# A change to a kernel

A Trainium2 kernel in raw Bass. Each change is traced through the code before it is run; then its result is given, and at the end why.

## The inputs

From the reference program:

~~~python
D_MODEL = 1024
BATCH = 1
SEQ = 512
DEPTH = 2
HEAD_DIM = 64
N_GROUPS = D_MODEL // HEAD_DIM
N_MEM_HEADS = 4
N_MIX_HEADS = N_GROUPS - N_MEM_HEADS
D_MIX = N_MIX_HEADS * HEAD_DIM
D_MEM = N_MEM_HEADS * HEAD_DIM
CHUNK = 128
Q_BLOCK = 128
N_MEM_TOKENS = 256
D_FF = 4 * D_MODEL
N_A_LAYERS = DEPTH - DEPTH // 2
N_B_LAYERS = DEPTH // 2
DN_ALPHA = (2 * DEPTH) ** 0.25
DN_BETA = (8 * DEPTH) ** -0.25
LN_EPS = 1e-5
kernel_name = "yoco_gmlp_fox_memory_hybrid"
_drawn_inputs = setup_inputs
def setup_inputs(seed: int = 0) -> dict:
    key = jax.random.key(seed)
    ks = jax.random.split(key, 20)
    f32 = jnp.float32
    d = D_MODEL
    nrm = lambda k, shp: jax.random.normal(k, shp, f32)
    x = nrm(ks[0], (BATCH, SEQ, d))
    mem = nrm(ks[1], (BATCH, N_MEM_TOKENS, d))
    a_w_in = nrm(ks[2], (N_A_LAYERS, d, 2 * D_MIX + D_MEM)) * d ** -0.5
    a_sgu_ln_g = 1.0 + 0.02 * nrm(ks[3], (N_A_LAYERS, D_MIX))
    a_sgu_ln_b = 0.02 * nrm(ks[4], (N_A_LAYERS, D_MIX))
    a_w_s = nrm(ks[5], (N_A_LAYERS, N_MIX_HEADS, CHUNK, CHUNK)) * (0.5 * CHUNK ** -0.5)
    a_b_s = 1.0 + 0.02 * nrm(ks[6], (N_A_LAYERS, N_MIX_HEADS, CHUNK))
    kv_wk = nrm(ks[7], (d, D_MIX)) * d ** -0.5
    kv_wv = nrm(ks[8], (d, D_MIX)) * d ** -0.5 * DN_BETA
    kv_wf = nrm(ks[9], (d, N_MIX_HEADS)) * d ** -0.5
    kv_w = jnp.concatenate([kv_wk, kv_wv, kv_wf], axis=-1)
    kv_b_f = jnp.linspace(1.0, 6.0, N_MIX_HEADS, dtype=f32) + 0.01 * nrm(ks[10], (N_MIX_HEADS,))
    b_w_q = nrm(ks[11], (N_B_LAYERS, d, D_MIX + D_MEM)) * d ** -0.5
    mk = nrm(ks[12], (DEPTH, d, D_MEM)) * d ** -0.5
    mv = nrm(ks[13], (DEPTH, d, D_MEM)) * d ** -0.5 * DN_BETA
    mem_w_kv = jnp.concatenate([mk, mv], axis=-1)
    w_o = nrm(ks[14], (DEPTH, D_MIX + D_MEM, d)) * (D_MIX + D_MEM) ** -0.5 * DN_BETA
    ln_g = 1.0 + 0.02 * nrm(ks[15], (DEPTH, 2, d))
    ln_b = 0.02 * nrm(ks[16], (DEPTH, 2, d))
    w_up = nrm(ks[17], (DEPTH, d, D_FF)) * d ** -0.5
    w_down = nrm(ks[18], (DEPTH, D_FF, d)) * D_FF ** -0.5 * DN_BETA
    return {"x": x, "mem": mem, "a_w_in": a_w_in, "a_sgu_ln_g": a_sgu_ln_g,
            "a_sgu_ln_b": a_sgu_ln_b, "a_w_s": a_w_s, "a_b_s": a_b_s,
            "kv_w": kv_w, "kv_b_f": kv_b_f, "b_w_q": b_w_q, "mem_w_kv": mem_w_kv,
            "w_o": w_o, "ln_g": ln_g, "ln_b": ln_b, "w_up": w_up, "w_down": w_down}
def setup_inputs(seed=0):
    import zlib
    import numpy as np
    out = dict(_drawn_inputs(seed))
    spreads = {}
    factors = {'mem': 4.469, 'a_sgu_ln_g': 28.711, 'a_sgu_ln_b': 29.714, 'a_b_s': 8.0, 'mem_w_kv': 3.627}
    for name, (base, spread) in spreads.items():
        noise = np.random.default_rng([zlib.crc32(name.encode()), seed]).standard_normal(out[name].shape)
        drawn = base * np.exp(spread * noise) if base else spread * noise
        out[name] = __import__('jax').numpy.asarray(drawn.astype(out[name].dtype))
    for name, factor in factors.items():
        out[name] = (out[name] * factor).astype(out[name].dtype)
    return out
~~~

## The kernel

This version passes the check below. Parts that the changes do not touch are left out, as marked.

~~~python
from contextlib import ExitStack
import concourse.bass as bass
from concourse import mybir
from concourse.alu_op_type import AluOpType as ALU
ACT = mybir.ActivationFunctionType
AX = mybir.AxisListType
F32 = mybir.dt.float32
F32R = mybir.dt.float32r
P = 128
HALF = P // 2
MASKED = -1.0e37
LN_EPS = 1e-5
class Pos:
    def __init__(self, base, trip=None, step=0):
        self.base, self.trip, self.step = base, trip, step
    def at(self, off=0, mul=1):
        n = self.base * mul + off
        return n if self.trip is None else self.trip * (self.step * mul) + n
    def half(self, off=0):
        n = (self.base + off) // 2
        return n if self.trip is None else self.trip * (self.step // 2) + n
    def plus(self, off):
        return Pos(self.base + off, self.trip, self.step)
    def times(self, mul, off=0):
        return Pos(self.base * mul + off, self.trip, self.step * mul)
    @property
    def slot(self):
        return self.base % 2
def wait(engine, semaphore, value):
    if not (isinstance(value, int) and value <= 0):
        engine.wait_ge(semaphore, value)
def trunk_kernel(nc, x, mem, a_w_in, a_sgu_ln_g, a_sgu_ln_b, a_w_s, a_b_s, kv_w, kv_b_f, b_w_q,
                 mem_w_kv, w_o, ln_g, ln_b, norms, w_up, w_down, out):
    _, T, D = out.shape
    M = mem.shape[2]
    KT = D // P
    TT = T // P
    MT = M // P
    HEADS = a_w_s.shape[1]
    PAIRS = HEADS // 2
    DMIX = HEADS * HALF
    MEMPAIRS = (D - DMIX) // P
# ... lines 43 to 45 left out
    ALPHA = float(2 * w_up.shape[0]) ** 0.25
# ... lines 47 to 49 left out
    B_AQ = G_AQ = 4
# ... lines 51 to 58 left out
    B_FOX, G_FOX = 96, 86
# ... lines 60 to 66 left out
    HT = T // 2
    STEP_A, STEP_B, STEP_FOX, STEP_LAST = 0, 2, 3, 8
# ... lines 69 to 75 stand in the diff
    H_MV = 16
    H_STEP = [0, 1]
    Q_MEM, Q_AQ, Q_BQ = [0, 4], 2, 6
    ctx = ExitStack()
    with ctx:
        def psum(name):
            return ctx.enter_context(nc.psum_tensor(name, [P, 512], F32))
        def sem(name):
            return ctx.enter_context(nc.semaphore(name))
        base = [(nc.sbuf_base + 63) // 64 * 64]
        def put(name, shape, dtype, offset=None):
            size = 4
            for n in shape[1:]:
                size *= n
            if offset is None:
                offset = base[0]
                base[0] += (size + 63) // 64 * 64
            assert offset + size <= nc.sbuf_usable_end, (name, offset + size)
            return nc.alloc_sbuf_tensor_at(name, shape, dtype, offset=offset)
        K1 = 1024
        X0 = base[0]
        x_hi = put("x_hi", [P, KT, T], F32R)
        x_lo = put("x_lo", [P, KT, T], F32R)
        w_hi = put("w_hi", [P, 2, KT, P], F32R)
        w_lo = put("w_lo", [P, 2, KT, P], F32R)
        x32 = put("x32", [P, KT, T], F32)
        w_raw = put("w_raw", [P, 2, KT, P], F32)
        mk_twice = put("mk_twice", [P, 2 * MEMPAIRS, M], F32R)
        mk_rest = put("mk_rest", [P, 2 * MEMPAIRS, M], F32R)
        mv_hi = put("mv_hi", [P, MT, MEMPAIRS * P], F32R)
# ... lines 106 to 115 stand in the diff
        inv_sum = put("inv_sum", [P, 16], F32)
        sgu_stats = put("sgu_stats", [P, TT, PAIRS // 2, 6], F32)
# ... lines 118 to 120 left out
        wf_raw = put("wf_raw", [P, KT, HEADS], F32)
        wf_hi = put("wf_hi", [P, KT, HEADS], F32R)
        wf_lo = put("wf_lo", [P, KT, HEADS], F32R)
        bf_row = put("bf_row", [P, HEADS], F32)
# ... lines 125 to 127 left out
        mix_hi = put("mix_hi", [P, KT, T], F32R, top)
        mix_lo = put("mix_lo", [P, KT, T], F32R, top + 16 * K1)
# ... lines 130 to 144 left out
        memt_hi = put("memt_hi", [P, KT, M], F32R, top)
        memt_lo = put("memt_lo", [P, KT, M], F32R, top + 8 * K1)
        mem_raw = put("mem_raw", [P, KT, M], F32, top + 16 * K1)
        open_hi = put("open_hi", [P, OPEN - 2, KT, P], F32R, A0)
        open_raw = put("open_raw", [P, OPEN - 2, KT, P], F32, A0 + 24 * K1)
        open_lo = put("open_lo", [P, OPEN - 2, KT, P], F32R, A0 + 40 * K1)
# ... lines 151 to 165 left out
        lf_hi = put("lf_hi", [P, TT, P], F32R, B0 + 22 * K1)
        lf_lo = put("lf_lo", [P, TT, P], F32R, B0 + 24 * K1)
# ... lines 168 to 170 left out
        f_neg = put("f_neg", [P, TT, HEADS], F32, B0 + 28 * K1 + 384)
        f_exp = put("f_exp", [P, TT, HEADS], F32, B0 + 28 * K1 + 576)
        f_ln = put("f_ln", [P, TT, HEADS], F32, B0 + 28 * K1 + 768)
        f_sp = put("f_sp", [P, TT, HEADS], F32, B0 + 28 * K1 + 960)
# ... lines 175 to 179 left out
        shift = put("shift", [P, T], F32, L0)
        shift_in = put("shift_in", [P, T], F32R, L0 + 2 * K1)
# ... lines 182 to 211 left out
        proj = [psum("proj0"), psum("proj1")]
        sc = [psum("sc0"), psum("sc1")]
        tr = [psum("tr0"), psum("tr1")]
        pv = [psum("pv0"), psum("pv1")]
# ... lines 216 to 218 left out
        w_hi_ready, w_split = sem("w_hi_ready"), sem("w_split")
        w_used = sem("w_used")
        part_done = sem("part_done")
        proj_free = [sem("proj_free0"), sem("proj_free1")]
        qk_hi = sem("qk_hi")
        fox_q_hi, fox_k_hi, k_copied = sem("fox_q_hi"), sem("fox_k_hi"), sem("k_copied")
        tr_done, tr_hi, tr_free = sem("tr_done"), sem("tr_hi"), sem("tr_free")
        x_hi_ready, x_ready = sem("x_hi_ready"), sem("x_ready")
# ... lines 227 to 229 left out
        open_landed = [sem(f"open_landed{c}") for c in range(1, OPEN)]
# ... lines 231 to 237 stand in the diff
        const_ready, const_r, ws_masked = sem("const_ready"), sem("const_r"), sem("ws_masked")
# ... lines 239 to 252 left out
        f_done, f_out, lf_zeroed, f_step, f_act, cum_done = sem("f_done"), sem("f_out"), sem("lf_zeroed"), sem("f_step"), sem("f_act"), sem("cum_done")
        relu_sq, h_hi_ready, h_ready = sem("relu_sq"), sem("h_hi_ready"), sem("h_ready")
        shift_ready, shift_done, shifted = sem("shift_ready"), sem("shift_done"), sem("shifted")
        shift_out, pre_shifted = sem("shift_out"), sem("pre_shifted")
# ... lines 257 to 273 left out
        def weights(b):
            if b.trip is None and 2 <= b.base < OPEN:
                return open_hi[:, b.base - 2], open_lo[:, b.base - 2]
            for units in (SPLIT_UNITS, AHEAD_UNITS):
                if b.trip is None and b.base in units:
                    n = units.index(b.base)
                    return split_hi[n][:, :, :], split_lo[n][:, :, :]
            if b.trip is None and b.base in LEAD_UNITS:
                return lead_hi[:, :, :], lead_lo[:, :, :]
            return w_hi[:, b.slot], w_lo[:, b.slot]
# ... lines 284 to 301 left out
        def part_g(n, h, j):
            return Pos(G_LN[n] + WHOLE[n] + h * (KT - WHOLE[n]) + j - WHOLE[n])
# ... lines 304 to 317 left out
        def fox(s):
            return STEP_FOX <= s.base <= STEP_LAST
        def double(s):
            return s.trip is None and s.base == STEP_B
# ... lines 322 to 331 left out
        def own_rows(head):
            return slice(head * HALF, (head + 1) * HALF)
        def other_rows(head):
            return own_rows(1 - head)
# ... lines 336 to 443 left out
        def _(pe):
            def products(target, terms, start=True, stop=True):
                for n, (lhs, rhs) in enumerate(terms):
                    last = pe.matmul(target, lhs, rhs, start=start and n == 0,
                                     stop=stop and n == len(terms) - 1)
                return last
            def block_terms(b, k, hi, lo):
# ... lines 451 to 457 stand in the diff
                    if n == 0:
                        pe.wait_ge(w_split, b.at(1))
                        if start:
                            wait(pe, proj_free[g.slot], g.half())
# ... lines 462 to 471 stand in the diff
                    if n == 0:
                        pe.wait_ge(w_split, b.at(1))
# ... lines 474 to 480 stand in the diff
                    last.then_inc(part_done, 1)
            def turned(bank, pieces):
                at = 0
                for piece in pieces:
                    rows, n = piece.shape[0], piece.shape[-1]
                    last = pe.transpose(bank[0:n, at:at + rows], piece, ident[0:rows, 0:rows])
                    at += rows
                return last
            def transposes(t, pieces):
                wait(pe, tr_free, t.at(-1))
                turned(tr[t.slot], pieces).then_inc(tr_done, 1)
            def first_projection():
                bank = proj[0][:, 0:M]
                for half in range(2):
                    tiles = range(half * KT // 2, (half + 1) * KT // 2)
# ... lines 496 to 500 left out
                    pe.wait_ge(w_split if half else first_lo, 1)
                    for k in tiles:
                        pe.matmul(bank, w_lo[:, 0, k], memt_hi[:, k], start=False, stop=False)
                    for k in tiles:
                        if k % 2 == 0:
                            pe.wait_ge(mem_split, k // 2 + 1)
                        last = pe.matmul(bank, w_hi[:, 0, k], memt_lo[:, k], start=False, stop=k == KT - 1)
                last.then_inc(w_used, 1)
            def memory_projection(layer, c, parts=(0, KT)):
                def ready(k):
                    if k % 2 == 0:
# ... lines 512 to 528 stand in the diff
                    pe.wait_ge(proj_free[g.slot], g.half(2))
                transposes(Pos(T_MV), [v_tmp[:, c, m * P:(m + 1) * P] for m in range(MT) for c in range(2)])
            def scores(s, u):
                head, i, n = u // TT, u % TT, keys(s, u) * P
                here = slice(i * P, (i + 1) * P)
                wait(pe, exp_done, s.at(u - 1, 8))
                bank = sc[u % 2]
                if fox(s):
                    c = step_kind(s).slot
                    if u == 0:
                        g = step_kind(s).times(3, G_FOX)
                        for q in (g, g.plus(1)):
                            pe.wait_ge(proj_free[q.slot], Pos(q.base, q.trip, q.step).half(2))
# ... lines 542 to 562 left out
            def turn(s, u):
                pe.wait_ge(probs_ready, s.at(u + 1, 8))
                tiles = [probs[:, u % 2, j * P:(j + 1) * P] for j in range(keys(s, u))]
# ... lines 566 to 587 left out
            def attend(s, head):
# ... lines 589 to 598 left out
                tiles = TT if fox(s) else MT
# ... lines 600 to 608 left out
            def turn_values(s, j):
                g = j.times(3, G_FOX + 2)
                pe.wait_ge(proj_free[g.slot], g.half(2))
                if double(s):
# ... lines 613 to 615 left out
                for t in range(TT):
                    last = pe.transpose(values_bank(s)[:, t * P:(t + 1) * P], v_tmp[:, g.slot, t * P:(t + 1) * P], ident[:, :])
# ... lines 618 to 624 stand in the diff
                        c = at[n] // KT
                        project(b.plus(c), g.plus(c), x_hi, x_lo, parts=(at[n] - c * KT, at[n + 1] - c * KT))
# ... lines 627 to 651 left out
            def project_two(b, g, n, between=None):
                blocks = (b, g), (b.plus(1), g.plus(1))
                def high(c, k, h):
                    (u, q), own = blocks[c], tokens(h)
                    wh, wl = weights(u)
# ... lines 657 to 686 left out
            out_order = [6, 7, 0, 1, 2, 3, 4, 5]
            def out_start(layer, c, n):
                def ready(n):
                    if layer:
                        pe.wait_ge(mix_ready, 2 * STEP_B + n + 1 if n < 2 else 2 * (STEP_FOX + n - 2) + 2)
# ... lines 692 to 695 left out
                project(Pos(B_WO[layer] + c), Pos(G_WO[layer] + c), mix_hi, mix_lo, order=out_order,
                        ready=ready, parts=(n, n + 1))
            def out_projection(layer):
# ... lines 699 to 708 stand in the diff
                part(4, 1, (0, 3))
                layer_sums(n, 0, False)
# ... lines 711 to 715 left out
            def shift_sum(n):
                pe.wait_ge(shift_ready, n + 1)
                products(sc[0][:, :], [(ones_r[:, :], shift_in[:, :])]).then_inc(shift_done, 1)
# ... lines 719 to 745 left out
            def row_terms(k, t, n):
                hi, lo = down_parts(k)
# ... lines 748 to 776 left out
            def feed_forward(layer):
                for half in range(2):
# ... lines 779 to 801 left out
                    def down(b, g, ready=False):
                        for c in range(2):
                            project(b.plus(c), g, h_hi[:, c * KT:(c + 1) * KT], h_lo[:, c * KT:(c + 1) * KT],
                                    ready=(lambda n: pe.wait_ge(h_ready, h0 + c * KT + n + 1)) if ready else None,
# ... lines 806 to 864 left out
            def cumulate():
                pe.wait_ge(f_act, 3)
                pe.wait_ge(f_step, 5)
                pe.wait_ge(tri_set, 2)
                pe.wait_ge(exp_done, 8 * STEP_B + 7)
                for t in range(TT):
                    span = tri_r[:, 0:T - t * P]
                    last = products(sc[0][:, t * P:T], [(lf_hi[:, t], span), (lf_lo[:, t], span)],
                                    t == 0, t == TT - 1)
# ... lines 874 to 882 stand in the diff
                if k in X_REST:
# ... lines 884 to 892 stand in the diff
            turn_z(PAIRS - 1)
            project(Pos(B_AU), Pos(G_AU), x_hi, x_lo, parts=(3, KT))
            project(Pos(B_AU + 1), Pos(G_AU + 1), x_hi, x_lo)
            for n in range(2, PAIRS):
                project(Pos(B_AU + n), Pos(G_AU + n), x_hi, x_lo)
# ... lines 898 to 931 left out
        def _(act):
            def prepare(b):
                if b.trip is None and b.base >= B_DN[1][1] + 2 * KT:
                    return
                act.wait_ge(*landed(b))
                wait(act, w_used, space(b))
                act.copy(weights(b)[0], raw(b)).then_inc(w_hi_ready, 1)
# ... lines 939 to 949 left out
            def halves(b, g, own, other=None, scale=1.0):
                act.wait_ge(w_used, b.at(1))
# ... lines 952 to 956 left out
                last.then_inc(qk_hi, 1)
            def plain(b, g, target, function=ACT.Copy):
                act.wait_ge(w_used, b.at(1))
                act.activation(target, proj[g.slot][:, 0:target.shape[-1]], function).then_inc(proj_free[g.slot], 1)
            def memory_hi(layer, n):
                pair = slice(2 * n, 2 * n + 2)
                act.wait_ge(mem2_landed if layer else mem_landed[n // 2], 16)
                act.copy(mem_hi[layer][:, pair], mem_in[layer][:, pair]).then_inc(mem_hi_ready, 1)
            def memory_projection(layer, c):
# ... lines 966 to 972 stand in the diff
                act.wait_ge(w_used, B_MEM[0][2 + m] + 1)
                act.copy(mv_hi[:, m], proj[G_MEM[0][2 + m] % 2][:, 0:M]).then_inc(mv_hi_ready, 1)
            def memory_values():
                turned_hi(Pos(T_MV), mv_hi[:, :, :], tr[T_MV % 2][:, :].rearrange("p (m c) -> p m c", m=MT))
            def memory_queries(b, g, c):
                halves(b, g, [qm[own_rows(head), 2 * c + head, :] for head in range(2)], scale=SCALE)
# ... lines 979 to 1006 left out
            def step_projection(s, b, g, c):
                if s.base < STEP_B:
                    wait(act, z_turned, g.base - G_AV - 1)
                plain(b, g, v_tmp[:, g.slot, :])
            def fox_head(b, g, c, head):
                j, rows = (g.base - G_FOX) // 3 % 2, own_rows(head)
                act.wait_ge(w_used, b.at(1))
                act.activation((qs, ks)[c][rows, j, head, :], proj[g.slot][rows, :], ACT.Copy,
                               scale=(SCALE, 1.0)[c]).then_inc((fox_q_hi, fox_k_hi)[c], 1)
            def pair_step(s, b=None, g=None, values=None, late=None):
                mixing = b is not None and s.base < STEP_B
                reading = b is not None and s.base >= STEP_B
# ... lines 1019 to 1025 stand in the diff
                    if ahead(s):
                        exponentials(s, u)
                    if u >= 2:
# ... lines 1029 to 1034 stand in the diff
                        for head in range(2):
                            fox_head(b, g, 0, head)
                    if reading and u in (5, 6):
                        fox_head(b.plus(1), g.plus(1), 1, u - 5)
# ... lines 1039 to 1041 left out
                if double(s):
                    act.wait_ge(cum_done, 1)
                    act.copy(cum[:, :], sc[0][:, :]).then_inc(f_act, 1)
# ... lines 1045 to 1084 left out
            def feed_forward(layer):
                for half in range(2):
# ... lines 1087 to 1096 left out
                    first = 2 if half else 4
# ... lines 1098 to 1171 left out
            def trunk_hi(tiles):
                for k in tiles:
                    act.wait_ge(x_landed[k // 2], 16)
                    act.copy(x_hi[:, k], x32[:, k]).then_inc(x_hi_ready, 1)
            for half in range(2):
# ... lines 1177 to 1180 left out
                act.wait_ge(first_landed[half], 16)
                act.copy(w_hi[:, 0, part], w_raw[:, 0, part]).then_inc(w_hi_ready if half else first_hi, 1)
# ... lines 1183 to 1190 stand in the diff
            prepare(Pos(B_AQ))
            natural_values(0)
            trunk_hi(range(4, KT))
            natural_values(1)
            prepare(Pos(B_AQ + 1))
            memory_queries(Pos(B_AQ), Pos(G_AQ), 0)
            prepare(Pos(B_AV))
            memory_queries(Pos(B_AQ + 1), Pos(G_AQ + 1), 1)
# ... lines 1199 to 1237 left out
            memory_projection(1, 1)
# ... lines 1239 to 1242 left out
            for c in range(MEMPAIRS):
                if c:
# ... lines 1245 to 1261 stand in the diff
                    pair_step(Pos(STEP_FOX + j, i, 2), Pos(B_FOX + 3 * (j + 1), i, 6),
                              Pos(G_FOX + 3 * (j + 1), i, 6), values=Pos(j + 1, i, 2))
            pair_step(Pos(7), Pos(B_FOX + 15), Pos(G_FOX + 15), values=Pos(5))
            pair_step(Pos(STEP_LAST), late=Pos(B_WO[1] + 1))
            out_projection(1)
            act.dma_start(g_out[:, :], ln_g[1, 1:2, :].broadcast_to([P, D])).then_inc(out_landed, 16)
            act.dma_start(b_out[:, :], ln_b[1, 1:2, :].broadcast_to([P, D])).then_inc(out_landed, 16)
# ... lines 1269 to 1272 left out
            for t in range(TT):
                act.wait_ge(y_step, 2 * t + 1)
                act.activation(y_root[:, t:t + 1], y_mv[:, t, 1:2], ACT.Sqrt, bias=eps[:, 0:1]).then_inc(y_rooted, 1)
# ... lines 1276 to 1278 left out
        def _(dve):
            def rest(target, whole, hi):
                return dve.tensor_tensor(target, whole, hi.bitcast(F32), ALU.subtract)
            def prepare(b):
                if b.trip is None and b.base >= B_DN[1][1] + 2 * KT:
                    return
                dve.wait_ge(w_hi_ready, b.at(1))
                hi, lo = weights(b)
                rest(lo, raw(b), hi).then_inc(w_split, 1)
            def prepare_row(k):
                b = Pos(B_DN[1][1] + k)
                hi, lo = down_parts(k)
# ... lines 1291 to 1351 left out
            def turned_probs(s, u):
                n, t = keys(s, u), tr_index(s, u)
                hi, lo = turned_places(s, u)
# ... lines 1355 to 1403 left out
            def cum_rows(pair):
                dve.wait_ge(f_step, 6)
# ... lines 1406 to 1410 left out
            def pair_step(s, b=None, g=None, values=None, late=None):
                mixing = b is not None and s.base < STEP_B
                reading = b is not None and s.base >= STEP_B
                if ahead(s):
                    row_max(s, 0)
                for u in range(8):
                    if not ahead(s):
                        row_max(s, u)
                    if mixing and u in (0, 3, 6):
# ... lines 1420 to 1425 stand in the diff
                        if u + 1 < 8:
# ... lines 1427 to 1432 left out
                    if mixing and u in (4, 7):
# ... lines 1434 to 1448 left out
                if double(s):
# ... lines 1450 to 1452 left out
                    last.then_inc(f_step, 1)
# ... lines 1454 to 1456 left out
                if values is not None:
                    dve.wait_ge(vt_hi, values.at(1))
                    rest(v_lo[:, values.slot], values_bank(s)[:, :].rearrange("p (t c) -> p t c", t=TT),
                         v_hi[:, values.slot]).then_inc(vt_ready, 1)
            def residual(n, b, g, j, first=True, target=None):
                tile = x32_tile(j)
                dve.wait_ge(w_used, b.at(1))
                dve.scalar_tensor_tensor(out=tile if target is None else target, in0=tile, scalar=ALPHA if first else 1.0, in1=proj[g.slot][:, :],
                                         op0=ALU.mult, op1=ALU.add).then_inc(proj_free[g.slot], 1)
            def shift_tiles(n, g):
# ... lines 1467 to 1496 stand in the diff
                dve.wait_ge(shift_out, n + 1)
            def moments(n, h):
                m, own = 2 * n + h, slice(2 * h, 2 * h + 2)
                dve.wait_ge(stat_done, 2 * m + 1)
                dve.tensor_scalar(ln_mean[:, own], stat[h][0][:, 0:2], 1.0 / D, None, ALU.mult).then_inc(ln_step, 1)
                dve.wait_ge(ln_step, 5 * m + 1)
                dve.tensor_tensor(ln_var[:, own], ln_mean[:, own], ln_mean[:, own], ALU.mult).then_inc(ln_step, 1)
                dve.wait_ge(ln_step, 5 * m + 2)
                dve.wait_ge(stat_done, 2 * m + 2)
                dve.scalar_tensor_tensor(out=ln_var[:, own], in0=stat[h][1][:, 0:2], scalar=1.0 / D, in1=ln_var[:, own],
                                         op0=ALU.mult, op1=ALU.subtract).then_inc(ln_step, 1)
# ... lines 1508 to 1510 left out
                dve.tensor_tensor(ln_move[:, own], ln_mean[:, own], ln_rstd[:, own], ALU.mult).then_inc(ln_step, 1)
# ... lines 1512 to 1525 left out
            def feed_forward(layer):
                for half in range(2):
                    def up(tile):
# ... lines 1529 to 1533 left out
                        raw, here = h_raw[:, tile.slot:tile.slot + 1, :], bass.ds(tile.at(), 1)
# ... lines 1535 to 1539 left out
                    first = 2 if half else 4
# ... lines 1541 to 1557 left out
                    for j in range(2):
                        for c in range(2):
                            prepare(Pos(b + 2 * j + c + 1))
                        residual(n, Pos(b + 2 * j + 1), Pos(g + j), Pos(j), False)
                    take_shift(n)
                    shift_tiles(n, g)
                    with dve.Fori(0, KT // 2 - 2) as i:
# ... lines 1565 to 1575 stand in the diff
                    moments(n, 0)
                    finish(n, 0, {3: (lambda: part_residual(n, b + 13, 6, 1),)})
# ... lines 1578 to 1583 left out
            def out_projection(layer):
                b, g, n = B_WO[layer], G_WO[layer], 2 * layer
                for j in range(2):
                    residual(n, Pos(b + j), Pos(g + j), Pos(j))
                for j in range(2):
                    prepare(Pos(b + j + 3))
# ... lines 1590 to 1608 stand in the diff
                finish(n, 0, {0: (lambda: part_residual(n, b + 4, 4, 1),), 4: (lambda: part_residual(n, b + 5, 5, 1),)})
                prepare(Pos(b + 8))
                part_residual(n, b + 6, 6, 1)
                prepare(Pos(b + 9))
                part_residual(n, b + 7, 7, 1)
# ... lines 1614 to 1619 stand in the diff
                part = slice(half * KT // 2, (half + 1) * KT // 2)
                dve.wait_ge(w_hi_ready if half else first_hi, 1)
                rest(w_lo[:, 0, part], w_raw[:, 0, part], w_hi[:, 0, part]).then_inc(w_split if half else first_lo, 1)
# ... lines 1623 to 1629 left out
            def trunk_rest(k):
                dve.wait_ge(x_hi_ready, k + 1)
                rest(x_lo[:, k], x32[:, k], x_hi[:, k]).then_inc(x_rest, 1)
# ... lines 1633 to 1708 left out
            dve.tensor_copy(f_turned[0:HEADS, :], pv[1][0:HEADS, :]).then_inc(f_out, 1)
            memory_values()
            dve.wait_ge(f_done, 2)
            dve.tensor_tensor(f_log[:, :, :], pv[1][:, 0:TT * HEADS].rearrange("p (t h) -> p t h", t=TT),
                              bf_row[:, :].rearrange("p (a h) -> p a h", a=1).broadcast_to([P, TT, HEADS]), ALU.add).then_inc(f_step, 1)
            dve.wait_ge(f_step, 1)
# ... lines 1715 to 1729 stand in the diff
            pair_step(Pos(7), Pos(B_FOX + 15), Pos(G_FOX + 15), values=Pos(5))
# ... lines 1731 to 1755 left out
        def _(pool):
# ... lines 1757 to 1761 left out
            def trunk_lo(m, k, own=slice(0, T)):
                pool.wait_ge(x_hi_ready, KT * m + k + 1)
                if m:
                    pool.wait_ge(fin_ready, KT * (m - 1) + k + 1)
                pool.tensor_tensor(x_lo[:, k, own], x32[:, k, own], x_hi[:, k, own].bitcast(F32), ALU.subtract).then_inc(x_ready, 1)
            pool.memset(eps[:, :], LN_EPS)
# ... lines 1768 to 1772 left out
                               pattern=[[-1, P]], channel_multiplier=1).then_inc(const_ready, 1)
# ... lines 1774 to 1779 stand in the diff
            pool.wait_ge(w_used, B_MEM[0][3] + 1)
            pool.memset(bs_raw[:, :, :], 0.0).then_inc(bs_cleared, 1)
            pool.wait_ge(ws_landed, 16)
            pool.affine_select(out=ws_raw[:, :, :], in_=ws_raw[:, :, :], compare_op=ALU.is_ge, fill=0.0, base=0,
                               pattern=[[0, HEADS], [1, P]], channel_multiplier=-1).then_inc(ws_masked, 1)
            behind(pool.memset(head_rows[:, :], 0.0))
            for n, row in enumerate((64, 96, 1, 33)):
# ... lines 1787 to 1800 left out
            def add_tile(n, j, g):
                first = j.base == 1
# ... lines 1803 to 1886 left out
~~~

## The check

Each version is built for the chip and then run in the instruction-level simulator with its race detector on. The run must end, and the outputs must be finite and agree with the reference within bounds. A version can fail by a data race, a semaphore race, a deadlock, NaN or inf, wrong values, a read of memory that it has not written, or a refusal by the build. The simulator fills memory that was never written with NaN and refuses most reads of bytes that still belong to an earlier tile.

## Change 1, to the kernel above

~~~diff
--- before.py
+++ after.py
@@ -69,7 +69,7 @@
     T_MV = 16
     T_STEP = [0, 1]
     OPEN = 6
-    WARM = 26
+    WARM = 13
     X_REST = [3, 5, 7]
     Z_BANK = [0, 1, 0, 1, 1, 0]
     LATE = 4
@@ -106,10 +106,11 @@
         mv_lo = put("mv_lo", [P, MT, MEMPAIRS * P], F32R)
         ident = put("ident", [P, P], F32)
         ones_r = put("ones_r", [P, P], F32R)
-        ones_f = put("ones_f", [P, P], F32)
+        minus_r = put("minus_r", [P, P], F32R)
         causal = put("causal", [P, T], F32)
         head_rows = put("head_rows", [P, PAIRS], F32)
-        eps = put("eps", [P, 1], F32)
+        eps_one = put("eps_one", [P, 2], F32)
+        eps, ones_f = eps_one[:, 0:1], eps_one[:, 1:2]
         par = put("par", [P, 64], F32)
         neg_max = put("neg_max", [P, 16], F32)
         row_sum = put("row_sum", [P, 16], F32)
@@ -231,7 +232,7 @@
         x_rest = sem("x_rest")
         first_hi, first_lo = sem("first_hi"), sem("first_lo")
         mem_hi_ready, mem_split = sem("mem_hi_ready"), sem("mem_split")
-        mv_hi_ready = sem("mv_hi_ready")
+        mv_hi_ready, mk_copied = sem("mv_hi_ready"), sem("mk_copied")
         ws_hi_ready, ws_split = sem("ws_hi_ready"), sem("ws_split")
         mem2_landed, ws_landed = sem("mem2_landed"), sem("ws_landed")
         par_landed, sgu_landed, wf_landed = sem("par_landed"), sem("sgu_landed"), sem("wf_landed")
@@ -451,7 +452,7 @@
                 wh, wl = weights(b)
                 return [(wh[:, k], hi), (wh[:, k], lo), (wl[:, k], hi)]
             def project(b, g, hi, lo, columns=T, order=range(KT), ready=None, parts=(0, KT),
-                        start=True, stop=True):
+                        start=True, stop=True, shifted=False):
                 bank = proj[g.slot]
                 for n in range(*parts):
                     k = order[n]
@@ -462,10 +463,12 @@
                     if ready:
                         ready(n)
                     last = products(bank[:, 0:columns], block_terms(b, k, hi[:, k], lo[:, k]),
-                                    start and n == 0, stop and n == KT - 1)
+                                    start and n == 0, stop and n == KT - 1 and not shifted)
+                if shifted and parts[1] == KT:
+                    last = products(bank[:, 0:columns], [(minus_r[:, :], shift_in[:, :])], False)
                 if parts[1] == KT:
                     last.then_inc(w_used, 1)
-            def project_part(b, g, hi, lo, h, order=range(KT), parts=(0, KT), start=True, stop=True):
+            def project_part(b, g, hi, lo, h, order=range(KT), parts=(0, KT), start=True, stop=True, shifted=False):
                 own = tokens(h)
                 for n in range(*parts):
                     k = order[n]
@@ -474,7 +477,9 @@
                         if start:
                             wait(pe, proj_free[g.slot], g.half())
                     last = products(proj[g.slot][:, 0:HT], block_terms(b, k, hi[:, k, own], lo[:, k, own]),
-                                    start and n == 0, stop and n == KT - 1)
+                                    start and n == 0, stop and n == KT - 1 and not shifted)
+                if shifted and parts[1] == KT:
+                    last = products(proj[g.slot][:, 0:HT], [(minus_r[:, :], shift_in[:, own])], False)
                 if parts[1] == KT and h:
                     last.then_inc(w_used, 1)
                 elif parts[1] == KT and stop:
@@ -512,17 +517,31 @@
                         pe.wait_ge(mem_split, layer * KT // 2 + k // 2 + 1)
                 project(Pos(B_MEM[layer][c]), Pos(G_MEM[layer][c]), mem_hi[layer], mem_lo[layer], M, parts=parts,
                         ready=ready if c == 0 else None)
+            def by_passes(b, g, bank, passes):
+                wait(pe, proj_free[g.slot], g.half())
+                for n, (signal, count, each, pairs) in enumerate(passes):
+                    pe.wait_ge(signal, count)
+                    for k, (lhs, rhs) in enumerate(pairs):
+                        if each:
+                            each(k)
+                        last = pe.matmul(bank, lhs, rhs, start=n == 0 and k == 0, stop=n == len(passes) - 1 and k == KT - 1)
+                last.then_inc(w_used, 1)
+            def opening_projection(b, g, hi, lo, hi_there=None, lo_there=None, columns=T):
+                wh, wl = weights(b)
+                tiles = range(KT)
+                by_passes(b, g, proj[g.slot][:, 0:columns], (
+                    (w_hi_ready, b.base + 1, hi_there, [(wh[:, k], hi[:, k]) for k in tiles]),
+                    (w_split, b.base + 1, None, [(wl[:, k], hi[:, k]) for k in tiles]),
+                    (w_split, b.base + 1, lo_there, [(wh[:, k], lo[:, k]) for k in tiles])))
             def natural_values(m):
                 b, g = B_MEM[0][2], Pos(G_MEM[0][2 + m])
                 here = slice(m * P, (m + 1) * P)
                 bank = proj[g.slot][:, 0:M].rearrange("p (c n) -> p c n", c=2)
-                pe.wait_ge(w_split, b + 2)
-                wait(pe, proj_free[g.slot], g.half())
-                for k in range(KT):
-                    mh, ml = memt_hi[:, k, here], memt_lo[:, k, here]
-                    wh, wl = open_hi[:, 0:2, k, :], open_lo[:, 0:2, k, :]
-                    last = products(bank, [(mh, wh), (mh, wl), (ml, wh)], k == 0, k == KT - 1)
-                last.then_inc(w_used, 1)
+                tiles = range(KT)
+                by_passes(b, g, bank, (
+                    (w_hi_ready, b + 2, None, [(memt_hi[:, k, here], open_hi[:, 0:2, k, :]) for k in tiles]),
+                    (w_hi_ready, b + 2, None, [(memt_lo[:, k, here], open_hi[:, 0:2, k, :]) for k in tiles]),
+                    (w_split, b + 2, None, [(memt_hi[:, k, here], open_lo[:, 0:2, k, :]) for k in tiles])))
             def memory_values():
                 for c in range(2, 4):
                     g = Pos(G_MEM[1][c])
@@ -618,7 +637,7 @@
                 last.then_inc(vt_done, 1)
             def pair_step(s, b=None, g=None, values=None, extra=None):
                 mixing = b is not None and s.base < STEP_B
-                at = [0, 4, 6] if mixing else [0, 5, 7] if s.base == STEP_B else [0, 3, 6]
+                at = [0, 4, 6] if mixing else [0, 0, 4] if s.base == STEP_B else [0, 3, 6]
                 at += [8, 11, 14, 16, 18, 19, 21, 24]
                 def filler(n):
                     if b is not None:
@@ -699,10 +718,10 @@
                 b, g, n = Pos(B_WO[layer]), Pos(G_WO[layer]), 2 * layer
                 project(b.plus(2), g.plus(2), mix_hi, mix_lo, order=out_order, parts=(0, 5))
                 shift_sum(n)
-                project(b.plus(2), g.plus(2), mix_hi, mix_lo, order=out_order, parts=(5, KT))
-                project(b.plus(3), g.plus(3), mix_hi, mix_lo, order=out_order)
+                project(b.plus(2), g.plus(2), mix_hi, mix_lo, order=out_order, parts=(5, KT), shifted=True)
+                project(b.plus(3), g.plus(3), mix_hi, mix_lo, order=out_order, shifted=True)
                 def part(j, h, parts=(0, KT)):
-                    project_part(b.plus(j), part_g(n, h, j), mix_hi, mix_lo, h, out_order, parts)
+                    project_part(b.plus(j), part_g(n, h, j), mix_hi, mix_lo, h, out_order, parts, shifted=True)
                 for j in range(4, KT):
                     part(j, 0)
                 layer_sums(n, 0, True)
@@ -874,9 +893,10 @@
                 last.then_inc(cum_done, 1)
             pe.wait_ge(const_r, 2)
             for n in range(WARM):
-                pe.matmul(pv[1][:, 0:P], ones_r[:, :], ones_r[:, :], start=True, stop=True)
+                pe.matmul(pv[1][:, :].rearrange("p (a n) -> p a n", a=TT), ones_r[:, :],
+                          ones_r[:, :].rearrange("p (a n) -> p a n", a=1).broadcast_to([P, TT, P]), start=True, stop=True)
             first_projection()
-            memory_projection(0, 1)
+            opening_projection(Pos(1), Pos(1), memt_hi, memt_lo, columns=M)
             for m in range(MT):
                 natural_values(m)
             def trunk_ready(k):
@@ -884,9 +904,10 @@
                     pe.wait_ge(x_rest, X_REST.index(k) + 1)
                 else:
                     pe.wait_ge(x_ready, k + 1 - sum(n < k for n in X_REST))
-            project(Pos(B_AQ), Pos(G_AQ), x_hi, x_lo, ready=trunk_ready)
+            opening_projection(Pos(B_AQ), Pos(G_AQ), x_hi, x_lo, lambda k: pe.wait_ge(x_hi_ready, k + 1), trunk_ready)
             project(Pos(B_AQ + 1), Pos(G_AQ + 1), x_hi, x_lo)
             pe.wait_ge(const_ready, 4)
+            pe.wait_ge(mk_copied, 2 * MEMPAIRS)
             for s in range(2):
                 pair_step(Pos(STEP_A + s), Pos(B_AV + 3 * s), Pos(G_AV + 3 * s))
             project(Pos(B_AU), Pos(G_AU), x_hi, x_lo, parts=(0, 3))
@@ -966,7 +987,7 @@
                 b, g = Pos(B_MEM[layer][c]), Pos(G_MEM[layer][c])
                 if c < 2:
                     halves(b, g, [mk_twice[own_rows(head), 2 * c + head, :] for head in range(2)],
-                           [mk_twice[other_rows(head), 2 * c + head, :] for head in range(2)])
+                           [mk_twice[other_rows(head), 2 * c + head, :] for head in range(2)] if layer else None)
                 else:
                     plain(b, g, v_tmp[:, c - 2, 0:M])
             def natural_values(m):
@@ -1019,7 +1040,7 @@
                 for u in range(8):
                     if mixing and u in (0, 3, 6):
                         prepare(b.plus(u // 3 + 1))
-                    if reading and u in (0, 4, 7):
+                    if reading and u in (4, 7) or fox(s) and reading and u == 0:
                         prepare(b.plus((u + 2) // 3 + (u == 0)))
                     if late is not None and u == 1:
                         prepare(late)
@@ -1029,6 +1050,12 @@
                         turned_probs(s, u - 2)
                     if not ahead(s):
                         exponentials(s, u)
+                    if double(s) and u == 0:
+                        act.wait_ge(f_step, 4)
+                        act.wait_ge(lf_zeroed, 2)
+                        for r in range(0, P, 32):
+                            last = act.copy(lf_hi[:, :, r:r + HEADS], f_sp[:, :, :])
+                        last.then_inc(f_act, 1)
                     if mixing and u in (2, 5):
                         step_projection(s, b.plus(u // 3), g.plus(u // 3), u // 3)
                     if reading and u == 2:
@@ -1183,8 +1210,8 @@
             memory_hi(0, 2)
             memory_hi(0, 3)
             prepare(Pos(1))
+            prepare(Pos(2))
             memory_projection(0, 0)
-            prepare(Pos(2))
             prepare(Pos(3))
             memory_projection(0, 1)
             trunk_hi(range(4))
@@ -1245,17 +1272,13 @@
                     prepare(Pos(B_BQ + c + 1))
                 memory_queries(Pos(B_BQ + c), Pos(G_BQ + c), c)
             memory_values()
+            prepare(Pos(B_FOX + 1))
             act.wait_ge(tri_set, 1)
             act.copy(tri_r[:, :], tri_f[:, :]).then_inc(tri_set, 1)
             act.wait_ge(f_step, 2)
             act.activation(f_exp[:, :, :], f_abs[:, :, :], ACT.Exp).then_inc(f_act, 1)
             act.wait_ge(f_act, 1)
             act.activation(f_ln[:, :, :], f_exp[:, :, :], ACT.Ln, bias=1.0).then_inc(f_act, 1)
-            act.wait_ge(f_step, 4)
-            act.wait_ge(lf_zeroed, 2)
-            for r in range(0, P, 32):
-                last = act.copy(lf_hi[:, :, r:r + HEADS], f_sp[:, :, :])
-            last.then_inc(f_act, 1)
             pair_step(Pos(STEP_B), Pos(B_FOX), Pos(G_FOX), values=Pos(0))
             with act.Fori(0, 2) as i:
                 for j in range(2):
@@ -1420,6 +1443,17 @@
                         prepare(b.plus(u // 3 + 1))
                     if reading and u in (0, 4):
                         prepare(b.plus(u // 4 + 1))
+                    if double(s) and u == 0:
+                        dve.wait_ge(f_step, 3)
+                        dve.wait_ge(f_act, 2)
+                        dve.tensor_tensor(f_sp[:, :, :], f_ln[:, :, :], f_neg[:, :, :], ALU.add).then_inc(f_step, 1)
+                    if double(s) and u == 1:
+                        dve.wait_ge(f_step, 4)
+                        dve.wait_ge(lf_zeroed, 2)
+                        dve.wait_ge(f_act, 3)
+                        for r in range(0, P, 32):
+                            last = rest(lf_lo[:, :, r:r + HEADS], f_sp[:, :, :], lf_hi[:, :, r:r + HEADS])
+                        last.then_inc(f_step, 1)
                     if late is not None and u == 1:
                         prepare(late)
                     if ahead(s):
@@ -1467,30 +1501,27 @@
                 for j in range(2):
                     dve.wait_ge(proj_free[j], g // 2 + 1)
                     dve.tensor_tensor(x32[:, j], x32[:, j], shift[:, :], ALU.subtract).then_inc(shifted, 1)
-            def shifted_residual(n, b, g, j, first=True):
+            def shifted_residual(n, b, g, j):
                 tile = x32_tile(j)
-                if first:
-                    dve.scalar_tensor_tensor(out=tile, in0=tile, scalar=ALPHA, in1=shift[:, :],
-                                             op0=ALU.mult, op1=ALU.subtract).then_inc(pre_shifted, 1)
-                else:
-                    dve.tensor_tensor(tile, tile, shift[:, :], ALU.subtract).then_inc(pre_shifted, 1)
-                dve.wait_ge(pre_shifted, j.at((KT - 2) * n - 1))
+                dve.tensor_tensor(tile, tile, shift[:, :], ALU.subtract).then_inc(pre_shifted, 1)
+                dve.wait_ge(pre_shifted, j.at(-1))
                 dve.wait_ge(w_used, b.at(1))
                 dve.tensor_tensor(tile, tile, proj[g.slot][:, :], ALU.add).then_inc(proj_free[g.slot], 1)
-            def pre_shift(n, j):
-                if n % 2:
-                    dve.tensor_tensor(x32[:, j], x32[:, j], shift[:, :], ALU.subtract).then_inc(pre_shifted, 1)
-                else:
-                    dve.scalar_tensor_tensor(out=x32[:, j], in0=x32[:, j], scalar=ALPHA, in1=shift[:, :],
-                                             op0=ALU.mult, op1=ALU.subtract).then_inc(pre_shifted, 1)
+            def pre_shift(j):
+                dve.tensor_tensor(x32[:, j], x32[:, j], shift[:, :], ALU.subtract).then_inc(pre_shifted, 1)
             def part_residual(n, b, j, h):
                 g, own = part_g(n, h, j), tokens(h)
                 if h:
                     dve.wait_ge(w_used, b + 1)
                 else:
-                    dve.wait_ge(pre_shifted, (KT - 2) * n + j - 1)
+                    if n % 2:
+                        dve.wait_ge(pre_shifted, j - 1)
                     dve.wait_ge(part_done, PART0[n] + j - WHOLE[n] + 1)
-                dve.tensor_tensor(x32[:, j, own], x32[:, j, own], proj[g.slot][:, 0:HT], ALU.add).then_inc(proj_free[g.slot], 1)
+                if n % 2:
+                    dve.tensor_tensor(x32[:, j, own], x32[:, j, own], proj[g.slot][:, 0:HT], ALU.add).then_inc(proj_free[g.slot], 1)
+                else:
+                    dve.scalar_tensor_tensor(out=x32[:, j, own], in0=x32[:, j, own], scalar=ALPHA, in1=proj[g.slot][:, 0:HT],
+                                             op0=ALU.mult, op1=ALU.add).then_inc(proj_free[g.slot], 1)
             def take_shift(n):
                 dve.wait_ge(shift_done, n + 1)
                 dve.tensor_scalar(shift[:, :], sc[0][:, :], 1.0 / P, None, ALU.mult).then_inc(shift_out, 1)
@@ -1565,11 +1596,11 @@
                         for j in range(2, 4):
                             for c in range(2):
                                 prepare(Pos(b + 2 * j + c + 1, i, 4))
-                            shifted_residual(n, Pos(b + 2 * j + 1, i, 4), Pos(g + j, i, 2), Pos(j, i, 2), False)
+                            shifted_residual(n, Pos(b + 2 * j + 1, i, 4), Pos(g + j, i, 2), Pos(j, i, 2))
                     prepare(Pos(b + 13))
-                    pre_shift(n, 6)
+                    pre_shift(6)
                     prepare(Pos(b + 14))
-                    pre_shift(n, 7)
+                    pre_shift(7)
                     prepare(Pos(b + 15))
                     part_residual(n, b + 13, 6, 0)
                     part_residual(n, b + 15, 7, 0)
@@ -1590,19 +1621,16 @@
                 take_shift(n)
                 shift_tiles(n, g)
                 for j in range(2, 4):
-                    shifted_residual(n, Pos(b + j), Pos(g + j), Pos(j))
+                    residual(n, Pos(b + j), Pos(g + j), Pos(j))
                     if j == 3:
                         prepare(Pos(b + 5))
                     if layer == 0:
                         memory_lo(1, j - 2)
                 for j in range(4, 6):
-                    pre_shift(n, j)
                     prepare(Pos(b + j + 2))
                     part_residual(n, b + j, j, 0)
                     if layer == 0:
                         memory_lo(1, j - 2)
-                for j in range(6, KT):
-                    pre_shift(n, j)
                 for j in range(6, KT):
                     part_residual(n, b + j, j, 0)
                 moments(n, 0)
@@ -1614,6 +1642,7 @@
                 moments(n, 1)
             dve.memset(ones_f[:, :], 1.0).then_inc(const_r, 1)
             dve.memset(ones_r[:, :].bitcast(F32), 1.0).then_inc(const_r, 1)
+            dve.memset(minus_r[:, :].bitcast(F32), -1.0 / P).then_inc(const_r, 1)
             memory_lo(0, 0)
             memory_lo(0, 1)
             for half in range(2):
@@ -1715,15 +1744,6 @@
             dve.scalar_tensor_tensor(out=f_abs[:, :, :], in0=f_log[:, :, :], scalar=-1.0, in1=f_log[:, :, :],
                                      op0=ALU.mult, op1=ALU.min).then_inc(f_step, 1)
             dve.tensor_scalar(f_neg[:, :, :], f_log[:, :, :], -1.0, 0.0, ALU.mult, ALU.max).then_inc(f_step, 1)
-            dve.wait_ge(f_step, 3)
-            dve.wait_ge(f_act, 2)
-            dve.tensor_tensor(f_sp[:, :, :], f_ln[:, :, :], f_neg[:, :, :], ALU.add).then_inc(f_step, 1)
-            dve.wait_ge(f_step, 4)
-            dve.wait_ge(lf_zeroed, 2)
-            dve.wait_ge(f_act, 3)
-            for r in range(0, P, 32):
-                last = rest(lf_lo[:, :, r:r + HEADS], f_sp[:, :, :], lf_hi[:, :, r:r + HEADS])
-            last.then_inc(f_step, 1)
             pair_step(Pos(STEP_B), Pos(B_FOX), Pos(G_FOX), values=Pos(0))
             for j in range(4):
                 pair_step(Pos(STEP_FOX + j), Pos(B_FOX + 3 * (j + 1)), Pos(G_FOX + 3 * (j + 1)), values=Pos(j + 1))
@@ -1774,6 +1794,12 @@
             for head in range(2):
                 pool.wait_ge(const_ready, 2 + head)
                 pool.memset(mk_rest[other_rows(head), head:2 * MEMPAIRS:2, :].bitcast(F32), 0.0).then_inc(const_ready, 1)
+            for c in range(MEMPAIRS):
+                pool.wait_ge(qk_hi, Q_MEM[0] + c + 1)
+                for head in range(2):
+                    own = 2 * c + head
+                    pool.tensor_copy(mk_twice[other_rows(head), own, :], mk_twice[own_rows(head), own, :]).then_inc(mk_copied, 1)
+                    pool.wait_ge(mk_copied, own + 1)
             for k in range(KT):
                 if k not in X_REST:
                     trunk_lo(0, k)
~~~

### Trace

1. The hunks in order.
- `WARM` 26 to 13.
- `ones_f` [P,P] is replaced by `minus_r` [P,P] F32R; `eps` and `ones_f` become columns 0 and 1 of `eps_one` [P,2].
- New semaphore `mk_copied`.
- `project` and `project_part` gain `shifted`: one more matmul `minus_r` x `shift_in` into `proj[g.slot]`.
- `by_passes` and `opening_projection` are new; `natural_values` runs in three passes on `w_hi_ready` and `w_split`.
- PE `at` for `STEP_B` becomes [0,0,4,...].
- The out-projection blocks 2 to 7 are `shifted=True`.
- The warm-up writes 512 columns of `pv[1]`; blocks 1 and `B_AQ` use `opening_projection`; PE waits `mk_copied >= 4`.
- ACT no longer writes the other rows of `mk_twice` for layer 0.
- ACT `prepare(B_FOX+1)` moves ahead of `pair_step`; the `lf_hi` copies move into `pair_step` at u=0.
- ACT `prepare(Pos(2))` moves ahead of `memory_projection(0, 0)`.
- DVE `f_sp` and `lf_lo` move into `pair_step` at u=0 and u=1.
- DVE `shifted_residual`, `pre_shift` and `part_residual` are recounted on `pre_shifted`.
- DVE `memset` of `minus_r` on `const_r`.
- Pool copies own rows to other rows of `mk_twice`.

2. `eps_one`. Pool writes column 0 with `pool.memset(eps[:, :], LN_EPS)`, and DVE writes column 1 with `dve.memset(ones_f[:, :], 1.0)`. The bytes are disjoint (0-3 and 4-7 per partition). `eps[:, 0:1]` is still a [P,1] bias. The readers of `ones_f`, which used to be 128 wide, are in lines left out. Space is unchanged: 512 + 64 bytes before and after.

3. `const_r`. The increments come from one engine: `ones_f` gives 1, `ones_r` gives 2, `minus_r` gives 3. `pe.wait_ge(const_r, 2)` covers `ones_r` as before. Is `minus_r` written before PE reads it? No wait on 3 is printed. The first read is in `out_projection(0)`, after PE has waited on many later DVE increments (`w_split`, `proj_free`). The DVE queue is strict FIFO according to the Trainium skill, "PSUM — Partial Sum Buffer", and the memset sits at the head of the stream. The order holds by way of those later signals. Whether the detector credits an earlier instruction through a later one's increment is not shown.

4. The shifted matmul, values. `shift_sum` forms `ones_r.T @ shift_in` in `sc[0]`, and `take_shift` scales it by `1.0 / P`. `minus_r.T @ shift_in` equals minus that same `shift`, and -1/128 is exact. Before: ALPHA*x - shift + proj. After: `residual` gives ALPHA*x + (proj - shift), which matches. For `parts=(5, KT)`, n=7 has stop False, and the extra product has start False and stop True, so the group stays open until it runs. For `part(4, 1, (0, 3))`, `parts[1]` is 3, so the shift is added only with the closing part. `shift_in` is ready through `pe.wait_ge(shift_ready, n + 1)` in `shift_sum`, which precedes every shifted call. PE now reads `shift_in` until block 7, h=1. It lies at L0+2K, and its next writer and its aliases are left out.

5. `pre_shifted` counts. Only n=1 and n=3 increment it now. The `Fori(0, 2)` loop has j in (2,3) with step 2. Trip 0 waits `j.at(-1)` = 1, 2 and trip 1 waits 3, 4, against counts 1 to 4. `pre_shift(6)` and `pre_shift(7)` give 5 and 6, and `part_residual` waits `j - 1` = 5 and 6. For n=1 these are exact.

6. Is n=3 served by the same lines? If so, the waits 1 to 6 would already be met by n=1's increments, and `tile - shift` followed by `tile + proj` would be an unguarded same-engine read after write. The last layer ends differently in the printed code: `prepare` returns at `B_DN[1][1] + 2 * KT`, and `prepare_row`, `row_terms` and `y_step` handle the second half of layer 1 by rows. The old wait `(KT - 2) * n` counted n=0,1,2 only. So n=3 appears to take the row path. The branch itself is left out, so no race is established here.

7. `opening_projection(Pos(1), Pos(1))`. `g.half()` = 0, so there is no wait. It waits `w_hi_ready >= 2`, then `w_split >= 2`, and uses bank `proj[1]`. `memt_hi` and `memt_lo` were all awaited in `first_projection` (`mem_split` up to 4). There are 24 matmuls, with start on the first, stop on the last and one `w_used` increment, as before.

8. `natural_values`. Here b = 2, an integer used only as `b + 2` = 4. `w_hi_ready >= 4` follows ACT's `prepare(Pos(3))`, so both `open_hi` slots are written. `w_split >= 4` covers `open_lo`. G = 2, 3 waits `proj_free[0] >= 1` and `proj_free[1] >= 1`. For `B_AQ` = 4, `x_hi_ready >= k+1` comes from `trunk_hi(range(4))` and `trunk_hi(range(4, KT))`. The second follows ACT's `natural_values(0)`, which needs `w_used >= 3`, and PE gives that earlier. No cycle forms. The early `prepare(Pos(2))` writes `open_hi[:, 0]`, a buffer of its own; `space(b)` is left out.

9. The Pool copies. c=0 waits `qk_hi >= 1` and c=1 waits `qk_hi >= 2`, each after ACT's own-row writes. Head 0 copies partitions 0-63 to 64-127, and head 1 copies the reverse. Each copy waits on its own `mk_copied` count 1 to 4, and PE waits for 4 before `scores`. DVE's `mk_rest` step reads own rows in lines left out, and Pool only reads those rows. Is a copy with different start partitions legal on Pool? The Trainium skill, "GPSIMD Engine Reference", gives each core its own 16 partitions for ordinary compute, and it does not state a rule for a shifted copy. The operands are SBUF, and both start at quadrant boundaries. This remains an open risk. `trunk_lo` now comes behind `qk_hi >= 2`, which needs only PE block 1, so PE's `trunk_ready` is not part of a cycle.

10. The `STEP_B` reorder. On ACT, `prepare(B_FOX+1)` runs once before the step, and the condition drops u=0 only when `fox(s)` is false, so the `w_hi_ready` count is unchanged. On DVE, u=0 runs `prepare(b+1)`, then waits `f_act >= 2`, which ACT's Ln gives before its `pair_step`; `f_step` becomes 4. At u=0 ACT issues `exponentials(s, 0)` and then waits for `f_step >= 4`. DVE needs nothing from ACT's step to reach that. At u=1 DVE waits `f_act >= 3`. If `not ahead(s)`, it first runs `row_max(s, 1)`, which needs PE's `scores(1)`; the wait there is `exp_done >= 16 + 0`, already met. `cumulate` waits `f_step >= 5` and `f_act >= 3`, the same counts as before. With `at`, filler 0 is empty, filler 1 covers parts (0,4), and the last filler still ends at 24.

11. Warm-up. The output is 4 x 128 fp32, one bank, with a stride-0 moving read of `ones_r`. Each matmul starts and stops its own group. No other engine touches `pv[1]` that early in the printed lines.

12. Weighing. No printed line shows a certain fault. The open risks, by when they are met: the stride-0 matmul operand and the partition-shifted Pool copy at build, the `minus_r` order, the longer life of `shift_in`, and `pre_shifted` should n=3 use it. The riskiest new access is PE's read of the Pool-written rows of `mk_twice`, closed by `pe.wait_ge(mk_copied, 2 * MEMPAIRS)`. The forecast is a pass, with a data race the likeliest alternative.

Verdict before the run: it passes the check (chance of passing: 62 in 100).

### Result

The version passed the check. It also gave the right result on a Trainium2 chip.

## Why change 1 passed

A near version failed with a data race:

~~~text
RaceCondition: Serialization hazard (Pool instruction with Q7 core 0 reading SBUF partitions 64-79 then Pool instruction with Q7 core 4 reading SBUF partitions 64-79): the earlier instruction is Pool instruction #16 and engine Pool is only synchronized with Pool instructions through #11 when the current instruction issues; two Q7 cores both reading, or both writing, the same 16 SBUF partitions at the same time can corrupt data and hang the Pool engine (seen on trn2 hardware). Make the Pool engine wait for the earlier instruction's completion before it issues the current one.
Earlier instruction:
[cut]
~~~

From that version to this one:

~~~diff
--- before.py
+++ after.py
@@ -1800,4 +1800,5 @@
                     own = 2 * c + head
                     pool.tensor_copy(mk_twice[other_rows(head), own, :], mk_twice[own_rows(head), own, :]).then_inc(mk_copied, 1)
+                    pool.wait_ge(mk_copied, own + 1)
             for k in range(KT):
                 if k not in X_REST:
~~~

The weakest place is the new Pool loop that fills the other rows of `mk_twice`. Head 0 copies partitions 0-63 to 64-127 and head 1 copies 64-127 to 0-63, back to back in the near version. Pool program order does not hold back the next instruction across the eight Q7 cores; the Trainium skill, "GPSIMD Engine Reference", states this for a read after another core's write. The deciding rule comes from the message: two Q7 cores both reading, or both writing, the same 16 partitions at once can corrupt data and hang Pool.

Cores are counted from the operand's start partition. The head 1 copy reads from partition 64, so core 0 reads 64-79. For c=1 that is the last copy, likely instruction #16. The next printed Pool instruction, likely the pair's second half, is the `tensor_tensor` in `trunk_lo(0, 0)`. It starts at partition 0, so core 4 reads 64-79. The copy touches `mk_twice` and `trunk_lo` touches `x32`, `x_hi` and `x_lo`, so this is no byte overlap.

`pool.wait_ge(mk_copied, own + 1)` makes Pool wait for each copy to complete (counts 1, 2, 3, 4) before it issues anything further. The wait for 4 separates the last copy from `trunk_lo`. The near version lacks that line. This version also gave the right result on a chip.

The trace in hindsight. The trace reached the pass but named a different risk: step 12 ranked PE's read behind `pe.wait_ge(mk_copied, 2 * MEMPAIRS)` as riskiest. Step 9 quoted the deciding waits (counts 1 to 4) without the hazard they close, and treated the shifted copy as a build question.

Two sentences overreach. Step 5 says that n=3 increments `pre_shifted`, which no printed line shows and which step 6 then doubts. Step 6 says the old wait `(KT - 2) * n` counted n=0,1,2 only, but that expression is written for any n and does not show which path n=3 takes.

The result settles the stride-0 warm-up operand, the partition-shifted Pool copy, the `minus_r` order, the longer life of `shift_in` and the `pre_shifted` counts: no refusal, no race reported, right values on the chip. Step 6 rested on a guess about the left-out n=3 branch; steps 2, 4, 8, 9 and 10 relied in part on left-out lines.

To carry over. When a change adds a Pool compute instruction whose operand starts at a partition other than 0, count the Q7 cores from that start. Check that Pool has its completion, by a wait or an explicit drain, before the next Pool instruction in which another core reads the same 16 partitions that it read, or writes the same 16 that it wrote, even when the bytes are disjoint.
